# A change to a kernel

A Trainium2 kernel in Tile. Each change is traced through the code before it is run; then its result is given, and at the end why.

## The inputs

From the reference program:

~~~python
D_MODEL = 1024
BATCH = 1
SEQ = 256
DEPTH = 2
MEM_LEN = 256
HEAD_DIM = 64
EPS = 1e-6
A_WIDTH = D_MODEL // 2
A_HEADS = A_WIDTH // HEAD_DIM
MOBA_BLOCK = 256
MOBA_TOPK = 3
MOBA_QCHUNK = 64
B_HEADS = 4
B_VW = D_MODEL // 4
B_DV = B_VW // B_HEADS
B_DK = B_DV // 2
B_KW = B_HEADS * B_DK
GATE_RANK = 16
GATE_TEMP = 16.0
GLA_CHUNK = 64
M_WIDTH = D_MODEL // 4
M_HEADS = 4
M_DH = M_WIDTH // M_HEADS
IN_SPLITS = (A_WIDTH, A_WIDTH, A_WIDTH, A_WIDTH,
             B_KW, B_KW, B_VW, B_VW, GATE_RANK,
             M_WIDTH, M_WIDTH)
IN_PROJ = sum(IN_SPLITS)
N_META = 16
N_MIXERS = 2
POOL_WINDOWS = (2, 4, 8, 16)
N_POOL_GROUPS = len(POOL_WINDOWS)
POOL_GROUP = D_MODEL // N_POOL_GROUPS
DIFF_HEAD_DIM = 64
DIFF_HEADS = D_MODEL // (2 * DIFF_HEAD_DIM)
D_FF = 256 * ((8 * D_MODEL // 3 + 255) // 256)
Q_BLOCK = 128
N_POOL_LAYERS = (DEPTH + 1) // 2
N_ATTN_LAYERS = DEPTH // 2
_drawn_inputs = setup_inputs
def setup_inputs(seed=0):
    out = dict(first_inputs(seed))
    for name, value in second_inputs(seed + 1).items():
        if name != "x":
            out[name + "_2"] = value
    return out
def setup_inputs(seed=0):
    import zlib
    import numpy as np
    out = dict(_drawn_inputs(seed))
    spreads = {}
    factors = {'g_pre': 3.799,
     'g_q_moba': 8.0,
     'g_k_moba': 8.0,
     'b_gate_up': 4.244,
     'g_gla_out': 8.0,
     'g_mem': 8.0,
     'g_q_mem': 8.0,
     'g_k_mem': 8.0,
     'ffn_norm_post_2': 25.008,
     'attn_lambda_q1_2': 141.64,
     'attn_lambda_k1_2': 134.192,
     'attn_lambda_q2_2': 43.041,
     'attn_subln_2': 200.0,
     'ffn_norm_pre_2': 7.192,
     'mix_norm_pre_2': 8.0,
     'mix_norm_post_2': 8.0,
     'pool_b_2': 8.0,
     'pool_scale_2': 5.846}
    for name, (base, spread) in spreads.items():
        noise = np.random.default_rng([zlib.crc32(name.encode()), seed]).standard_normal(out[name].shape)
        drawn = base * np.exp(spread * noise) if base else spread * noise
        out[name] = __import__('jax').numpy.asarray(drawn.astype(out[name].dtype))
    for name, factor in factors.items():
        out[name] = (out[name] * factor).astype(out[name].dtype)
    return out
~~~

## The kernel

This version passes the check below. Parts that the changes do not touch are left out, as marked.

~~~python
import math
from contextlib import ExitStack, contextmanager, nullcontext
import numpy as np
import concourse.bass as bass
import concourse.tile as tile
from concourse import mybir
F32 = mybir.dt.float32
F32R = mybir.dt.float32r
U32 = mybir.dt.uint32
AF = mybir.ActivationFunctionType
OP = mybir.AluOpType
AX = mybir.AxisListType
PSUM = bass.MemoryType.PSUM
D = 1024
S = 256
KD = 8
NMETA = 16
L2 = NMETA + S
FF = 2816
KF = FF // 128
# ... lines 21 to 26 stand in the diff
C_QA, C_KA, C_VA, C_GA, C_QB, C_KB, C_VB, C_GB, C_RB, C_QM, C_GM = (
    0, 512, 1024, 1536, 2048, 2176, 2304, 2560, 2816, 2832, 3088)
def block(name, idx, k, c, w=128):
# ... lines 30 to 39 stand in the diff
    for c in cols:
        for k in range(nk):
            p += block(name, idx, k, c)
    return p
def plan_kouter(name, idx, cols, ks):
    p = []
    for k in ks:
        for c in cols:
            p += block(name, idx, k, c)
    return p
# ... lines 50 to 56 stand in the diff
GP_BD = ()
GATES = (((4, 5), (0, 1), (2, 3), (6, 7)), ((4, 5), (6, 7), (0, 1), (2, 3)))
# ... lines 59 to 77 stand in the diff
        p += plan_cols("w_in", (l,), [(C_GA + 128 * m, C_GB + 128 * (m - 4), C_GM + 128 * (m - 6))[(m > 3) + (m > 5)]
                                      for m in (a, b)], KD)
    if l == 0:
        p += plan_mem(1)
    for g in WOUT_GROUPS:
        p += plan_kouter("w_out", (l,), [128 * m for m in g], WOUT_ORDER[l])
    return p
NG = 3
def plan_ffn(i, j):
    p = []
    for k in range(KD):
        for m in range(NG):
            p += block("ffn_w1_2", (i, j), k, 128 * m)
            p += block("ffn_w3_2", (i, j), k, 128 * m)
    for m in range(NG, KF):
        p += plan_cols("ffn_w1_2", (i, j), (128 * m,), KD)
        p += plan_cols("ffn_w3_2", (i, j), (128 * m,), KD)
    p += plan_cols("ffn_w2_2", (i, j), [128 * m for m in range(KD)], KF)
    return p
def plan_pool():
    p = []
    for g in range(4):
        for k in range(2):
            p += block("pool_w_2", (0, g), k, 0, 256)
    return p
def plan_attn():
    p = plan_kouter("attn_w_qkv_2", (0,), [2048 + 128 * m for m in range(6)], range(KD))
    p += plan_cols("attn_w_qkv_2", (0,), [2048 + 128 * m for m in (6, 7)], KD)
    for m in range(8):
        p += plan_cols("attn_w_qkv_2", (0,), (128 * m, 1024 + 128 * m), KD)
# ... lines 108 to 110 left out
def full_plan():
    p, bounds = plan_first(0) + plan_first(1), []
    for q in (plan_ffn(0, 0), plan_pool(), plan_ffn(0, 1), plan_ffn(1, 0), plan_attn(), plan_ffn(1, 1)):
        p += q
        bounds.append(len(p))
    return p, bounds
def vec_names():
    v = []
    for l in range(2):
        v += [("g_pre", (l,), 8), ("g_mem", (l,), 8), ("ffn_norm_pre_2", (l, 0), 8), ("ffn_norm_pre_2", (l, 1), 8),
              ("ffn_norm_post_2", (l, 0), 8), ("ffn_norm_post_2", (l, 1), 8), ("mix_norm_pre_2", (l,), 8),
              ("mix_norm_post_2", (l,), 8), ("g_q_moba", (l,), 1), ("g_k_moba", (l,), 1), ("g_q_mem", (l,), 1),
              ("g_k_mem", (l,), 1), ("b_gate_up", (l,), 1), ("g_gla_out", (l,), 1)]
    v += [("pool_b_2", (0,), 8), ("pool_scale_2", (0,), 8), ("attn_subln_2", (0,), 1)]
    v += [(f"attn_lambda_{n}_2", (0,), 1) for n in ("q1", "k1", "q2", "k2")]
    return v
VEC = {}
NVEC = 0
for _n, _i, _w in vec_names():
    VEC[_n, _i] = NVEC
    NVEC += _w
class Kern:
    def __init__(self, tc, ctx, io):
        self.tc, self.nc, self.io, self.ctx = tc, tc.nc, io, ctx
        self.uid = 0
        nc = self.nc
# ... lines 137 to 143 stand in the diff
        self.plan, self.bounds = full_plan()
        self.deferred = None
        self.pos = 0
        self.nchunk = -(-len(self.plan) // CH)
        self.chunks = {}
        self.loaded = 0
        self.table("natural_log_exp_and_others")
        self.vec = self.const.tile([128, NVEC + 512], F32, name="vec")
        nc.sync.dma_start(self.vec, io["vecs"])
        self.h = [self.res.tile([128, L2], F32, name=f"h{k}") for k in range(KD)]
        self.xh = [self.res.tile([128, L2], F32R, name=f"xh{k}") for k in range(KD)]
        self.xl = [self.res.tile([128, L2], F32R, name=f"xl{k}") for k in range(KD)]
# ... lines 156 to 162 left out
    def nm(self, s):
        self.uid += 1
        return f"{s}_{self.uid}"
    def gv(self, name, idx, k=0, w=1):
        o = VEC[name, idx] + k
        return self.vec[:, o:o + w]
    def table(self, name):
        self.tc.keep_in_program_order(self.nc.scalar.preload_act_table_set(name))
    def load_chunk(self, n, pieces=1):
        nc = self.nc
        raw = self.wraw.tile([128, CH * 128], F32, name=self.nm("raw"), tag="raw")
# ... lines 174 to 176 left out
        hi = self.whi.tile([128, CH * 128], F32R, name=self.nm("hi"), tag="hi")
        lo = self.wlo.tile([128, CH * 128], F32R, name=self.nm("lo"), tag="lo")
        st = min(w, ST)
        for a in range(0, CH * 128, st):
            s = slice(a, a + st)
# ... lines 182 to 184 left out
    def prefetch(self, n, after=()):
        while self.loaded < min(self.nchunk, n + WB):
# ... lines 187 to 191 left out
    def take(self, n, name):
        while self.plan[self.pos] is None:
            self.pos += 1
        assert self.plan[self.pos][0] == name, (self.plan[self.pos], name)
        c, o = divmod(self.pos, CH)
        assert o + n <= CH
        if o == 0 or c not in self.chunks:
            if c in self.chunks and any(0 < b - self.pos <= DEFER for b in self.bounds):
                self.deferred = c
            else:
                self.prefetch(c)
        self.pos += n
        hi, lo = self.chunks[c]
        s = slice(128 * o, 128 * (o + n))
        return hi[:, s], lo[:, s]
    def mm3(self, out, a, b, start, stop):
        mm = self.nc.tensor.matmul
        mm(out, a[1], b[0], start=start, stop=False)
        mm(out, a[0], b[1], start=False, stop=False)
        mm(out, a[0], b[0], start=False, stop=stop)
    def mm3s(self, outs, ws, x, start, stop):
        mm = self.nc.tensor.matmul
        for out, w in zip(outs, ws):
            mm(out, w[1], x[0], start=start, stop=False)
            mm(out, w[0], x[0], start=False, stop=False)
        for out, w in zip(outs, ws):
            mm(out, w[0], x[1], start=False, stop=stop)
    @contextmanager
    def psum(self, **tags):
        with self.tc.tile_pool(name=self.nm("psum"), bufs=1, space=PSUM, reuse_waits="tile") as p:
            for t, n in tags.items():
                self.banks[t] = p, n
            yield
        for t in tags:
            del self.banks[t]
    def bank(self, tag="mm"):
        p, n = self.banks[tag]
        return p.tile([128, 512], F32, name=self.nm(tag), tag=tag, bufs=n)
    def consts(self):
        nc, c = self.nc, self.const
        t = lambda n, s, dt=F32: c.tile(s, dt, name=n)
        ms = nc.gpsimd.memset
        self.eps = t("eps", [128, 1])
        ms(self.eps, EPS)
        self.eps2 = t("eps2", [128, 1])
        ms(self.eps2, EPS * EPS)
        self.one = t("one", [128, 1])
        ms(self.one, 1.0)
        self.mean = t("mean", [128, 128])
        ms(self.mean, 1.0 / D)
        self.blk = t("blk", [128, 128])
        ms(self.blk, 0.0)
        ms(self.blk[0:64, 0:64], 1.0 / 64)
        ms(self.blk[64:128, 64:128], 1.0 / 64)
        self.mean128 = t("mean128", [128, 128])
        ms(self.mean128, 1.0 / 128)
        self.ident = t("ident", [128, 128])
        ms(self.ident, 1.0)
        nc.gpsimd.affine_select(out=self.ident, in_=self.ident, pattern=[[-1, 128]], compare_op=OP.is_equal,
                                fill=0.0, base=0, channel_multiplier=1)
    def consts_first(self, c):
# ... lines 253 to 263 stand in the diff
        self.hmask = t("hmask", [128, 256])
        ms(self.hmask, 0.0)
        for h in range(4):
            ms(self.hmask[32 * h:32 * h + 32, 64 * h:64 * h + 64], 1.0)
        self.hm4 = t("hm4", [128, 4])
        ms(self.hm4, 0.0)
        for h in range(4):
            ms(self.hm4[32 * h:32 * h + 32, h:h + 1], 1.0)
        self.lmask = {}
        for T in (32, 16, 8, 4, 2, 1):
            m = t(f"lm{T}", [128, 64 // T, T])
            ms(m, 1.0)
            nc.gpsimd.affine_select(out=m, in_=m, pattern=[[-2 * T, 64 // T], [0, T]], compare_op=OP.is_ge, fill=0.0,
                                    base=0, channel_multiplier=1)
            nc.gpsimd.affine_select(out=m, in_=m, pattern=[[2 * T, 64 // T], [0, T]], compare_op=OP.is_ge, fill=0.0,
# ... lines 279 to 281 left out
        d0 = self.t1.tile([128, 512], F32, name="d0", tag="lg", bufs=4)[:, 0:256]
        nc.gpsimd.iota(d0, pattern=[[1, 256]], base=-128, channel_multiplier=-1, allow_small_or_imprecise_dtypes=True)
        nc.gpsimd.affine_select(out=d0, in_=d0, pattern=[[-1, 256]], compare_op=OP.is_ge, fill=-BIG, base=128,
                                channel_multiplier=1)
        for h in range(8):
            nc.gpsimd.tensor_scalar(self.alibi[:, h, :], d0, 2.0 ** (-(h + 1)), None, op0=OP.mult)
    def rsqrt(self, out, src, eps, n, tmp):
        self.nc.scalar.activation(tmp, src, AF.Ln, bias=eps, scale=1.0)
        self.nc.scalar.activation(out, tmp, AF.Exp, bias=0.0, scale=-0.5)
# ... lines 291 to 293 left out
    def split_scaled(self, hi, lo, x, g):
        a = self.nc.scalar.activation(hi, x, AF.Copy, scale=g)
        return a, self.nc.vector.scalar_tensor_tensor(lo, x, g, hi.bitcast(F32), op0=OP.mult, op1=OP.subtract)
    def sumsq(self, src, pool, n, tag, eng, qtag="sq"):
        nc = self.nc
        acc = pool.tile([128, n], F32, name=self.nm("acc"), tag=tag, bufs=1)
        for k, x in enumerate(src):
            if k == 0:
                nc.scalar.activation(acc, x, AF.Square)
            else:
                q = pool.tile([128, n], F32, name=self.nm("sq"), tag=qtag, bufs=2)
                nc.scalar.activation(q, x, AF.Square)
                eng.tensor_add(acc, acc, q)
        return acc
    def first_block(self):
        tc, nc = self.tc, self.nc
        with ExitStack() as ctx:
            P = lambda **k: ctx.enter_context(tc.tile_pool(**k))
            self.c1 = P(name="c1", bufs=1)
            self.p1 = P(name="p1", bufs=1)
            self.t1 = P(name="t1", bufs=2)
            self.consts_first(self.c1)
            ctx.enter_context(self.psum(mm=3, mb=3, gl=2))
# ... lines 317 to 320 left out
    def mem_prep(self, l):
        nc, p1, t1 = self.nc, self.p1, self.t1
        self.mh, self.ml = [], []
        if l == 0:
            t = p1.tile([128, KD, S], F32, name="memt", tag="ga")
            mt = [t[:, k, :] for k in range(KD)]
            nc.sync.dma_start(t, self.io["memt"].rearrange("k p n -> p k n"))
        else:
            mt = []
            for i, (p, tag) in enumerate(((p1, "att"), (t1, "X"))):
                t = p.tile([128, 4, S], F32, name=self.nm("memt"), tag=tag, bufs=1)
                mt += [t[:, k, :] for k in range(4)]
                nc.sync.dma_start(t, self.io["memt"][4 * i:4 * i + 4].rearrange("k p n -> p k n"))
        for k, m in enumerate(mt):
            hi = p1.tile([128, S], F32R, name=self.nm("mh"), tag=f"mh{k}")
            lo = p1.tile([128, S], F32R, name=self.nm("ml"), tag=f"ml{k}")
            self.split_scaled(hi, lo, m, self.gv("g_mem", (l,), k))
            self.mh.append(hi)
            self.ml.append(lo)
            if l == 0:
                if k == 0:
                    acc = t1.tile([128, S], F32, name="macc", tag="xacc", bufs=1)
                    nc.scalar.activation(acc, m, AF.Square)
                else:
                    q = t1.tile([128, S], F32, name=self.nm("mq"), tag="hsq")
                    nc.scalar.activation(q, m, AF.Square)
                    nc.gpsimd.tensor_add(acc, acc, q)
                self.macc = acc
# ... lines 349 to 363 stand in the diff
        nc.scalar.activation(sq, src, AF.Square)
        ps = self.bank("gl")
        nc.tensor.matmul(ps[:, :S], self.blk, sq, start=True, stop=True)
# ... lines 367 to 401 stand in the diff
        nc.scalar.activation(a, x, AF.Abs)
        nc.scalar.activation(a, a, AF.Exp, bias=0.0, scale=-1.0)
        nc.scalar.activation(a, a, AF.Ln, bias=self.one, scale=1.0)
        nc.vector.scalar_tensor_tensor(a, x, 0.0, a, op0=OP.min, op1=OP.subtract)
        nc.scalar.activation(a, a, AF.Exp)
        return a
    def dense(self, name, xh, xl, n, nk, o=0):
        ps = self.bank()
        for k in range(nk):
            w = self.take(1, name)
            self.mm3(ps[:, :n], w, (xh[k][:, o:o + n], xl[k][:, o:o + n]), k == 0, k == nk - 1)
# ... lines 413 to 441 stand in the diff
        h = [t[:, NMETA:] for t in self.h]
        xh = [t[:, NMETA:] for t in self.xh]
        xl = [t[:, NMETA:] for t in self.xl]
        for k in range(KD):
# ... lines 446 to 470 stand in the diff
        kb = p1.tile([128, S], F32, name=self.nm("kb"), tag="kb")
        nc.vector.scalar_tensor_tensor(qb, pqb[:, :S], 32.0 ** -0.5, r, op0=OP.mult, op1=OP.mult)
        nc.vector.tensor_mul(kb, pkb[:, :S], r)
# ... lines 474 to 500 stand in the diff
                    ps = self.dense("w_in", xh, xl, S, KD)
                    nc.vector.tensor_mul(ga[:, m, :], ps[:, :S], r)
                    if m == ms[0]:
                        yield
                sg = self.sigmoid(ga[:, ms[0]:ms[1] + 1, :].rearrange("p m n -> p (m n)"))
                for i, m in enumerate(ms):
# ... lines 507 to 566 stand in the diff
            for steps in ((0,), (1,), (0,), (0, 1), (1,)):
                for i in steps:
                    next(mem[i], None)
                fill(more)
        for _ in more:
            pass
        if l == 0:
            self.mem_prep(1)
            for _ in self.mem_kv(1):
# ... lines 576 to 584 stand in the diff
            for n, k in enumerate(WOUT_ORDER[l]):
                for p in ps:
# ... lines 587 to 592 stand in the diff
        ps = [self.bank("mb") for _ in range(2)]
        for a, b, qs in ((0, 128, slice(0, 128)), (128, 384, slice(128, 256))):
            for e in range(2):
                nc.tensor.matmul(ps[e][:, a:b], q[R[e], qs], k[R[e], 0:b - a], start=True, stop=True)
        lgs, pts = [], []
        for e in range(2):
            lg = t1.tile([128, 512], F32, name=self.nm("lg"), tag="lg", bufs=4)
            st = t1.tile([128, 4], F32, name=self.nm("sm"), tag="sm", bufs=4)
            for t, (a, b, c) in enumerate(((0, 128, 128), (128, 384, 0))):
                nc.vector.tensor_tensor_reduce(lg[:, a:b], ps[e][:, a:b], self.alibi[:, 2 * m + e, c:256], -1.0, BIG,
                                               OP.add, OP.min, st[:, t:t + 1])
                nc.scalar.activation(lg[:, a:b], lg[:, a:b], AF.Exp, bias=st[:, t:t + 1], scale=-1.0,
                                     accum_out=st[:, 2 + t:3 + t])
            nc.vector.reciprocal(st[:, 2:4], st[:, 2:4])
            for t, (a, b) in enumerate(((0, 128), (128, 384))):
                nc.vector.tensor_scalar(lg[:, a:b], lg[:, a:b], st[:, 2 + t:3 + t], None, op0=OP.mult)
            lgs.append(lg)
        yield
        for lg in lgs:
            pt = self.bank("mb")
            for b in range(3):
                nc.tensor.transpose(pt[:, 128 * b:128 * b + 128], lg[:, 128 * b:128 * b + 128], self.ident)
            pT = t1.tile([128, 512], F32, name=self.nm("pT"), tag="pT", bufs=2)
            nc.scalar.copy(pT[:, :384], pt[:, :384])
            pts.append(pT)
        yield
        po = self.bank("gl")
        for j in range(2):
# ... lines 621 to 629 stand in the diff
        R = [slice(64 * e, 64 * e + 64) for e in range(2)]
        ps = [self.bank("mb") for _ in range(2)]
        for t in range(2):
            for e in range(2):
                nc.tensor.matmul(ps[e][:, 256 * t:256 * t + 256], q[R[e], 128 * t:128 * t + 128], k[R[e], :],
                                 start=True, stop=True)
        lgs, pts = [], []
        for e in range(2):
            st = t1.tile([128, 4], F32, name=self.nm("sm"), tag="sm", bufs=4)
            nc.vector.tensor_reduce(st[:, 0:2], ps[e].rearrange("p (t n) -> p t n", t=2), axis=AX.X, op=OP.max,
                                    negate=True)
            lg = t1.tile([128, 512], F32, name=self.nm("lg"), tag="lg", bufs=4)
            for t in range(2):
                s = slice(256 * t, 256 * t + 256)
                nc.scalar.activation(lg[:, s], ps[e][:, s], AF.Exp, bias=st[:, t:t + 1], scale=1.0,
                                     accum_out=st[:, 2 + t:3 + t])
            nc.vector.reciprocal(st[:, 2:4], st[:, 2:4])
            for t in range(2):
                s = slice(256 * t, 256 * t + 256)
                nc.vector.tensor_scalar(lg[:, s], lg[:, s], st[:, 2 + t:3 + t], None, op0=OP.mult)
            lgs.append(lg)
        yield
        for lg in lgs:
            pt = self.bank("mb")
            for j in range(2):
                for t in range(2):
                    nc.tensor.transpose(pt[:, 256 * j + 128 * t:256 * j + 128 * t + 128],
                                        lg[:, 256 * t + 128 * j:256 * t + 128 * j + 128], self.ident)
            pT = t1.tile([128, 512], F32, name=self.nm("pT"), tag="pT", bufs=2)
            nc.scalar.copy(pT, pt)
            pts.append(pT)
        yield
        po = self.bank("mb")
        for j in range(2):
# ... lines 664 to 672 stand in the diff
        T1 = lambda n, sh=[128, S], tag=None: t1.tile(sh, F32, name=self.nm(n), tag=tag or n, bufs=1)
        wg = self.vec[0:16, NVEC + 128 * l:NVEC + 128 * l + 128]
        pz = self.bank("gl")
        nc.tensor.matmul(pz[:, :S], wg, rb, start=True, stop=True)
        bg = self.gv("b_gate_up", (l,))
        az = T1("az")
        nc.scalar.activation(az, pz[:, :S], AF.Abs, bias=bg, scale=1.0)
        nc.scalar.activation(az, az, AF.Exp, bias=0.0, scale=-1.0)
        nc.scalar.activation(az, az, AF.Ln, bias=self.one, scale=1.0)
        la = T1("la")
        nc.vector.tensor_scalar(la, pz[:, :S], bg, 0.0, op0=OP.add, op1=OP.min)
        nc.vector.tensor_sub(la, la, az)
        b = T1("b")
        nc.vector.tensor_tensor_scan(b, self.reset, la, 0.0, OP.mult, OP.add)
        eb = T1("eb")
        nc.scalar.activation(eb, b, AF.Exp, bias=0.0, scale=1.0 / 16)
        qe = p1.tile([128, S], F32, name=self.nm("qe"), tag="qe")
        nc.vector.tensor_mul(qe, qb, eb)
        b4 = b.rearrange("p (c t) -> p c t", c=4)
        kd = T1("kd", tag="az")
        nc.vector.tensor_sub(kd.rearrange("p (c t) -> p c t", c=4), b4, b4[:, :, 63:64].to_broadcast([128, 4, 64]))
        nc.scalar.activation(kd, kd, AF.Exp, bias=0.0, scale=-1.0 / 16)
        nc.vector.tensor_mul(kd, kd, kb)
        pt = self.bank("gl")
        for t in range(2):
            nc.tensor.transpose(pt[:, 128 * t:128 * t + 128], kd[:, 128 * t:128 * t + 128], self.ident)
# ... lines 699 to 701 left out
        for c in range(3):
            rows = slice(64 * (c % 2), 64 * (c % 2) + 64)
            pu = self.bank("gl")
            nc.tensor.matmul(pu[:, :S], kT[rows, c // 2, :], vb[rows, c // 2, :], start=True, stop=True)
            s = p1.tile([128, S], F32, name=self.nm("st"), tag=f"st{c}")
            nc.vector.tensor_mul(s, pu[:, :S], self.hmask)
            if c:
                nc.vector.scalar_tensor_tensor(s, st[-1], eb[:, 64 * c + 63:64 * c + 64], s, op0=OP.mult, op1=OP.add)
            st.append(s)
        yield
        TS = (32, 16, 8, 4, 2, 1)
        X = T1("X", [128, 6, S])
        for n, T in enumerate(TS):
            bb = b.rearrange("p (c t) -> p c t", t=2 * T)
            nc.vector.tensor_sub(X[:, n, :].rearrange("p (c t) -> p c t", t=2 * T), bb,
                                 bb[:, :, T - 1:T].to_broadcast([128, S // (2 * T), 2 * T]))
        Xf = X.rearrange("p n t -> p (n t)")
        nc.scalar.activation(Xf, Xf, AF.Abs)
        nc.scalar.activation(Xf, Xf, AF.Exp, bias=0.0, scale=-1.0 / 16)
        yield
        prod = T1("prod", tag="qkr")
        nc.gpsimd.tensor_mul(prod, qb, kb)
        pd = self.bank("gl")
# ... lines 725 to 728 left out
        att = p1.tile([128, 8, 128], F32, name=self.nm("att"), tag="att")
        for g in range(8):
            nc.scalar.activation(att[:, g, :], self.ident, AF.Copy, scale=dc[:, g:g + 1])
        def prepare(n):
            T = TS[n]
            v = X[:, n, :].rearrange("p (c u t) -> p c u t", u=2, t=T)
            for u, src in ((0, kb), (1, qb)):
                (nc.gpsimd if u in GP_MUL else nc.vector).tensor_mul(
                    v[:, :, u, :], v[:, :, u, :], src.rearrange("p (c u t) -> p c u t", u=2, t=T)[:, :, u, :])
            bd = t1.tile([128, 4, S // 2], F32, name=self.nm("bd"), tag="lg", bufs=4)
            (nc.gpsimd if n in GP_BD else nc.vector).tensor_tensor(
                bd.rearrange("p h (c t) -> p h c t", t=T),
                v[:, None, :, 1, :].to_broadcast([128, 4, S // (2 * T), T]),
                self.hm4[:, :, None, None].to_broadcast([128, 4, S // (2 * T), T]), op=OP.mult)
            return bd
        def finish(n, bd):
            T = TS[n]
            ps = self.bank("gl")
            for t in range(2):
                nc.tensor.matmul(ps[:, 256 * t:256 * t + 256], X[:, n, 128 * t:128 * t + 128],
                                 bd[:, :, 64 * t:64 * t + 64], start=True, stop=True)
            nc.vector.copy_predicated(
                att.rearrange("p g (c u t) -> p g c u t", u=2, t=T)[:, :, :, 1, :],
                self.lmask[T].bitcast(U32)[:, None, :, :].to_broadcast([128, 8, 64 // T, T]),
# ... lines 753 to 780 left out
    def rsq(self, out, src, eps, tmp):
        self.nc.scalar.activation(tmp, src, AF.Ln, bias=eps, scale=1.0)
        self.nc.scalar.activation(out, tmp, AF.Exp, bias=0.0, scale=-0.5)
    def boundary(self, fg, pss, g, after, lo=0, cols=False):
        nc, t2 = self.nc, self.t2
        R = lambda t: t[:, lo:]
        W = lambda nme, b=1: t2.tile([128, L2], F32, name=self.nm(nme), tag=nme, bufs=b)
        s, tmp = W("s"), W("ms")
        self.rsq(R(s), pss[:, lo:L2], self.eps, R(tmp))
        acc = W("acc")
        for k in range(KD):
# ... lines 792 to 794 left out
            add = nc.vector.tensor_add(R(h), R(h), R(fg[k])) if k == 0 else add
# ... lines 796 to 810 left out
    def token_scale(self, acc, after, lo=0, cols=False):
# ... lines 812 to 814 left out
        tmp = t2.tile([128, L2], F32, name=self.nm("rt"), tag="ms")
        if cols:
            rc = t2.tile([128, 4], F32, name=self.nm("rc"), tag="rc")
# ... lines 818 to 829 left out
    def branch_out(self, ps, m, gpost, c, lo, st, bias=None, direct=1):
        nc, t2 = self.nc, self.t2
        W = lambda nme, b=1: t2.tile([128, L2], F32, name=self.nm(nme), tag=nme, bufs=b)
        R = lambda t: t[:, lo:]
# ... lines 834 to 838 left out
        else:
            scale, b, sg, bg = bias
# ... lines 841 to 846 left out
            nc.gpsimd.tensor_add(R(st["acc"]), R(st["acc"]), R(q))
# ... lines 848 to 855 left out
    def ffn(self, i, j, scale, lo=0):
# ... lines 857 to 859 left out
        with self.psum(mm=7), self.tc.tile_pool(name=self.nm("ffn"), bufs=1, reuse_waits="tile") as fp:
            fh = [fp.tile([128, L2], F32R, name=self.nm("fh"), tag=f"fh{m}") for m in range(KF)]
            fl = [fp.tile([128, L2], F32R, name=self.nm("fl"), tag=f"fl{m}") for m in range(KF)]
            X = [(self.xh[k][:, lo:], self.xl[k][:, lo:]) for k in range(KD)]
            def act(m, pa, pb):
                W = lambda nme: t2.tile([128, L2], F32, name=self.nm(nme), tag=nme, bufs=2)[:, lo:]
# ... lines 866 to 879 left out
            for m in range(NG, KF):
                pa = self.dense("ffn_w1_2", self.xh, self.xl, n, KD, lo)
                pb = self.dense("ffn_w3_2", self.xh, self.xl, n, KD, lo)
# ... lines 883 to 889 left out
    def pool_mixer(self, scale):
        nc, t2 = self.nc, self.t2
        rc = scale()
        st = {}
        with self.psum(mm=7), self.tc.tile_pool(name="poolp", bufs=1, reuse_waits="tile") as pp:
# ... lines 895 to 932 left out
            for m in range(KD):
# ... lines 934 to 936 left out
                nc.tensor.matmul(ps[:, 16:160], zt[:, 0, f], m1[:, g, :], start=True, stop=False,
                                 skip_group_check=True)
                nc.tensor.matmul(ps[:, 0:32], zt[0:16, 2, f], m0[:, g, :], start=False, stop=False,
                                 skip_group_check=True)
                nc.tensor.matmul(ps[:, 144:272], zt[:, 1, f], m1[:, g, 0:128], start=False, stop=True,
                                 skip_group_check=True)
# ... lines 943 to 946 left out
    def diff_attention(self, scale):
        nc, t2 = self.nc, self.t2
        st_out = {}
        with self.psum(mm=3, at=4), self.tc.tile_pool(name="dap", bufs=1, reuse_waits="tile") as dp, \
                self.tc.tile_pool(name="dat", bufs=2, reuse_waits="tile") as dt:
            cm = dp.tile([128, L2], F32, name="cm")
            nc.gpsimd.memset(cm, 0.0)
            nc.gpsimd.affine_select(out=cm[:, 144:], in_=cm[:, 144:], pattern=[[-1, 128]], compare_op=OP.is_ge,
                                    fill=-BIG, base=0, channel_multiplier=1)
# ... lines 956 to 971 left out
            X = [(self.xh[k], self.xl[k]) for k in range(KD)]
# ... lines 973 to 994 left out
            def head(m):
# ... lines 996 to 1006 left out
                for a, b, qs in ((0, 144, slice(0, 128)), (144, 416, slice(128, 256))):
                    for c in range(2):
                        rows = slice(64 * c, 64 * c + 64)
# ... lines 1010 to 1042 left out
                sq = dt.tile([128, S], F32, name=self.nm("sq"), tag="dsq")
# ... lines 1044 to 1065 left out
            heads = [head(m) for m in range(8)]
# ... lines 1067 to 1077 left out
    def second_block(self):
        nc, tc = self.nc, self.tc
        with ExitStack() as ctx:
            self.t2 = ctx.enter_context(tc.tile_pool(name="t2", bufs=1, reuse_waits="tile"))
# ... lines 1082 to 1086 left out
            acc = self.sumsq(self.h, t2, L2, "acc", nc.gpsimd)
# ... lines 1088 to 1113 left out
def pack(inputs):
    A = {n: np.asarray(v) for n, v in inputs.items()}
    plan, _ = full_plan()
# ... lines 1117 to 1155 left out
~~~

## The check

Each version is built for the chip and then run in the instruction-level simulator with its race detector on. The run must end, and the outputs must be finite and agree with the reference within bounds. A version can fail by a data race, a semaphore race, a deadlock, NaN or inf, wrong values, a read of memory that it has not written, or a refusal by the build. The simulator fills memory that was never written with NaN and refuses most reads of bytes that still belong to an earlier tile. Tile gives a tile its slot at its first write; tiles of one tag take their slots in the order in which the code first writes them, while other ready work may be reordered; a deadlock over slots is found when the kernel is built.

## Change 1, to the kernel above

~~~diff
--- before.py
+++ after.py
@@ -21,6 +21,7 @@
 EPS = 1e-6
 CH = 8
 WB = 6
+RB = 4
 ST = 1024
 BIG = 1e30
 LAMBDA_INIT = 0.8 - 0.6 * math.exp(-0.3)
@@ -30,10 +31,13 @@
     return [(name, idx, 128 * k, c + 128 * n) for n in range(w // 128)]
 def plan_in(l):
     p = []
-    for k in range(KD):
-        p += block("w_in", (l,), k, C_VB, 256)
-        p += block("w_in", (l,), k, C_QB)
-        p += block("w_in", (l,), k, C_KB)
+    for k in range(0, KD, 2):
+        for j in (k, k + 1):
+            p += block("w_in", (l,), j, C_VB, 256)
+            p += block("w_in", (l,), j, C_QM, 256)
+        for j in (k, k + 1):
+            p += block("w_in", (l,), j, C_QB)
+            p += block("w_in", (l,), j, C_KB)
     return p
 def plan_cols(name, idx, cols, nk):
     p = []
@@ -50,7 +54,7 @@
 WOUT_ORDER = ((4, 5, 0, 1, 2, 3, 6, 7), (4, 5, 6, 7, 0, 1, 2, 3))
 GLA_HEAD = 0
 BP = ()
-STATS_K = 5
+STATS_K = 4
 DEFER = 12
 AFTER_K = 3
 GP_MUL = ()
@@ -59,19 +63,15 @@
 WOUT_GROUPS = ((0, 1, 2), (3, 4, 5), (6, 7))
 WO_GROUPS = ((0, 1, 2), (3, 4, 5, 6), (7,))
 def plan_mem(l):
-    p = plan_cols("w_mem_kv", (l,), (0, 128), KD)
+    p = []
     for k in range(KD):
-        p += block("w_mem_kv", (l,), k, 256, 256)
+        p += block("w_mem_kv", (l,), k, 0, 512)
     return p
 def plan_first(l):
     p = plan_in(l)
-    qm = plan_cols("w_in", (l,), [C_QM + 128 * m for m in range(2)], KD)
-    p += qm if l else []
-    p += plan_cols("w_in", (l,), [C_KA + 128 * m for m in range(4)], KD)
-    p += plan_cols("w_in", (l,), [C_QA + 128 * m for m in range(4)], KD)
-    p += [] if l else qm
-    for k in range(KD):
-        p += block("w_in", (l,), k, C_VA, 512)
+    for c in (C_KA, C_QA, C_VA):
+        for k in range(KD):
+            p += block("w_in", (l,), k, c, 512)
     if l == 0:
         p += plan_mem(0)
     for a, b in GATES[l]:
@@ -137,7 +137,7 @@
         P = lambda **k: ctx.enter_context(tc.tile_pool(**k))
         self.const = P(name="const", bufs=1)
         self.res = P(name="res", bufs=1)
-        self.wraw = P(name="wraw", bufs=WB)
+        self.wraw = P(name="wraw", bufs=RB)
         self.whi = P(name="whi", bufs=WB)
         self.wlo = P(name="wlo", bufs=WB)
         self.banks = {}
@@ -253,11 +253,6 @@
         nc = self.nc
         t = lambda n, s, dt=F32: c.tile(s, dt, name=n)
         ms = nc.gpsimd.memset
-        self.hsel = t("hsel", [128, 4, 8])
-        ms(self.hsel, 0.0)
-        for j in range(4):
-            for e in range(2):
-                ms(self.hsel[64 * e:64 * e + 64, j, 2 * j + e:2 * j + e + 1], 1.0 / 64)
         self.reset = t("reset", [128, 256])
         ms(self.reset, 1.0)
         ms(self.reset.rearrange("p (c t) -> p c t", c=4)[:, :, 0:1], 0.0)
@@ -349,15 +344,19 @@
     def stats(self, acc, r, rc):
         nc, t1 = self.nc, self.t1
         ps = self.bank("mb")
-        nc.tensor.matmul(ps[:, :S], self.mean, acc, start=True, stop=True)
+        if r is not None:
+            nc.tensor.matmul(ps[:, :S], self.mean, acc, start=True, stop=True)
         for t in range(2):
             nc.tensor.matmul(ps[:, S + 2 * t:S + 2 * t + 2], acc[:, 128 * t:128 * t + 128], self.mean[:, 0:2],
                              start=True, stop=True)
         tmp = t1.tile([128, S + 4], F32, name=self.nm("st"), tag="st", bufs=1)
-        nc.scalar.activation(tmp, ps[:, :S + 4], AF.Ln, bias=self.eps, scale=1.0)
-        nc.scalar.activation(r, tmp[:, :S], AF.Exp, bias=0.0, scale=-0.5)
-        nc.scalar.activation(rc, tmp[:, S:].rearrange("p (t two) -> p t two", two=2)[:, :, 0], AF.Exp, bias=0.0,
-                             scale=-0.5)
+        o = 0 if r is not None else S
+        nc.scalar.activation(tmp[:, o:], ps[:, o:S + 4], AF.Ln, bias=self.eps, scale=1.0)
+        if r is not None:
+            nc.scalar.activation(r, tmp[:, :S], AF.Exp, bias=0.0, scale=-0.5)
+        nc.scalar.activation(rc[:, 0:2], tmp[:, S:].rearrange("p (t two) -> p t two", two=2)[:, :, 0], AF.Exp,
+                             bias=0.0, scale=-0.5)
+        nc.vector.tensor_scalar(rc[:, 2:4], rc[:, 0:2], 0.125, None, op0=OP.mult)
     def headnorm(self, dst, src, g):
         nc, t1 = self.nc, self.t1
         sq = t1.tile([128, S], F32, name=self.nm("hsq"), tag="hsq")
@@ -367,35 +366,44 @@
         rr = t1.tile([128, S], F32, name=self.nm("hrr"), tag="hrr")
         self.rsqrt(rr, ps[:, :S], self.eps, S, sq)
         nc.vector.scalar_tensor_tensor(dst, src, g, rr, op0=OP.mult, op1=OP.mult)
-    def group_norm(self, tiles, gains):
+    def rows(self, name, x, w, tag="mm"):
+        ps = [self.bank(tag) for _ in range(2)]
+        for k in range(KD):
+            wk = self.take(w, name)
+            for t in range(2):
+                ts = slice(128 * t, 128 * t + 128)
+                self.mm3(ps[t][:, :128 * w], [p[k][:, ts] for p in x], wk, k == 0, k == KD - 1)
+            if k % 2 and k < KD - 1:
+                yield
+        yield ps
+    def row_norm(self, src, n, r, r8):
         nc, t1 = self.nc, self.t1
-        n = len(tiles)
-        ps = self.bank("mb")
-        for j, x in enumerate(tiles):
-            sq = t1.tile([128, S], F32, name=self.nm("gsq"), tag="hsq")
-            nc.scalar.activation(sq, x, AF.Square)
-            for t in range(2):
-                nc.tensor.matmul(ps[:, 8 * t:8 * t + 8], sq[:, 128 * t:128 * t + 128], self.hsel[:, j, :],
-                                 start=j == 0 and t == 0, stop=j == n - 1, skip_group_check=True)
-        v = ps[:, 0:16]
-        y = t1.tile([128, 16], F32, name=self.nm("gy"), tag="gy")
-        a = t1.tile([128, 16], F32, name=self.nm("gn"), tag="gn")
-        self.rsqrt(y, v, self.eps, S, a)
+        w = 64 * n
+        sq = t1.tile([128, 512], F32, name=self.nm("rsq"), tag="xn", bufs=3)[:, :w]
+        nc.scalar.activation(sq, src, AF.Square, scale=r8)
+        v, y, a = (t1.tile([128, 8], F32, name=self.nm(q), tag=q)[:, :n] for q in ("rv", "ry", "ra"))
+        heads = lambda z: z.rearrange("p (h d) -> p h d", h=n)
+        nc.vector.tensor_reduce(v, heads(sq), axis=AX.X, op=OP.add)
+        self.rsqrt(y, v, self.eps, n, a)
         nc.vector.tensor_mul(a, y, y)
         nc.vector.scalar_tensor_tensor(a, v, EPS, a, op0=OP.add, op1=OP.mult)
         nc.vector.scalar_tensor_tensor(y, a, -3.0, y, op0=OP.add, op1=OP.mult)
-        y3 = y.rearrange("p (t h) -> p t h", t=2)
-        for j, (x, g) in enumerate(zip(tiles, gains)):
-            if j % 2 == 0:
-                pb = self.bank("mb")
-                yx = t1.tile([128, 2, 4, 64], F32, name=self.nm("yx"), tag="lg", bufs=4)
-                nc.scalar.activation(yx, y3[:, :, 2 * j:2 * j + 4][:, :, :, None].to_broadcast([128, 2, 4, 64]), AF.Copy,
-                                     scale=-0.5)
-            o = S * (j % 2)
-            for t in range(2):
-                nc.tensor.transpose(pb[:, o + 128 * t:o + 128 * t + 128],
-                                    yx[:, t, 2 * (j % 2):2 * (j % 2) + 2, :].rearrange("p h n -> p (h n)"), self.ident)
-            nc.vector.scalar_tensor_tensor(x, x, g, pb[:, o:o + S], op0=OP.mult, op1=OP.mult)
+        xn = t1.tile([128, 512], F32, name=self.nm("xn"), tag="xn", bufs=3)[:, :w]
+        nc.vector.scalar_tensor_tensor(heads(xn), heads(src), r, y[:, :, None].to_broadcast([128, n, 64]),
+                                       op0=OP.mult, op1=OP.mult)
+        return xn
+    def features(self, xn, n, g, name, tag, bufs=1):
+        nc, out = self.nc, []
+        for j in range(0, n, 2):
+            pb = self.bank(tag)
+            for i in range(2):
+                for t in range(2):
+                    o = 256 * i + 128 * t
+                    nc.tensor.transpose(pb[:, o:o + 128], xn[t][:, 128 * (j + i):128 * (j + i) + 128], self.ident)
+            f = self.p1.tile([128, 512], F32, name=self.nm(name), tag=f"{name}{j // 2}", bufs=bufs)
+            nc.scalar.activation(f, pb, AF.Copy, scale=g)
+            out += [f[:, 0:S], f[:, S:]]
+        return out
     def sigmoid(self, x):
         nc = self.nc
         a = self.t1.tile([128, 2 * S], F32, name=self.nm("sl"), tag="sl", bufs=1)
@@ -413,29 +421,20 @@
         return ps
     def mem_kv(self, l):
         nc, p1, t1 = self.nc, self.p1, self.t1
-        mk = []
         if l == 0:
-            self.rmem = p1.tile([128, S], F32, name="rmem")
-            self.rmemc = p1.tile([128, 2], F32, name="rmemc")
-            self.stats(self.macc, self.rmem, self.rmemc)
-        for m in range(2):
-            ps = self.dense("w_mem_kv", self.mh, self.ml, S, KD)
-            d = p1.tile([128, S], F32, name=self.nm("mk"), tag=f"mk{m}", bufs=2)
-            nc.vector.tensor_mul(d, ps[:, :S], self.rmem)
-            mk.append(d)
-            yield
-        pmv = [self.bank(), self.bank()]
-        for k in range(KD):
-            wv = self.take(2, "w_mem_kv")
-            for t in range(2):
-                ts = slice(128 * t, 128 * t + 128)
-                self.mm3(pmv[t][:, :S], (self.mh[k][:, ts], self.ml[k][:, ts]), wv, k == 0, k == KD - 1)
-            if k % 2 and k < KD - 1:
+            self.rmem = p1.tile([128, 4], F32, name="rmem")
+            self.stats(self.macc, None, self.rmem)
+        for ps in self.rows("w_mem_kv", (self.mh, self.ml), 4):
+            if ps is None:
                 yield
         mv = p1.tile([128, 2, S], F32, name=self.nm("mv"), tag="mv", bufs=2)
+        xn = []
         for t in range(2):
-            nc.scalar.activation(mv[:, t, :], pmv[t][:, :S], AF.Copy, scale=self.rmemc[:, t:t + 1])
-        self.memkv = mk, mv
+            nc.scalar.activation(mv[:, t, :], ps[t][:, S:], AF.Copy, scale=self.rmem[:, t:t + 1])
+            xn.append(self.row_norm(ps[t][:, :S], 4, self.rmem[:, t:t + 1], self.rmem[:, 2 + t:3 + t]))
+        gk = p1.tile([128, 1], F32, name=self.nm("gkm"), tag="gkm", bufs=2)
+        nc.vector.tensor_scalar(gk, self.gv("g_k_mem", (l,)), -0.0625, None, op0=OP.mult)
+        self.memkv = self.features(xn, 2, gk, "mk", "mb", 2), mv
         yield
     def first_layer(self, l):
         nc, p1, t1 = self.nc, self.p1, self.t1
@@ -446,25 +445,26 @@
             self.split_scaled(xh[k], xl[k], h[k], self.gv("g_pre", (l,), k))
         acc = self.sumsq(h, t1, S, "xacc", nc.gpsimd if l else nc.vector, "hsq")
         r = p1.tile([128, S], F32, name=self.nm("r"), tag="r")
-        rc = p1.tile([128, 2], F32, name=self.nm("rc"), tag="rc")
-        gk8 = p1.tile([128, 2], F32, name=self.nm("gk8"), tag="gk8")
-        nc.vector.tensor_scalar(gk8[:, 0:1], self.gv("g_k_moba", (l,)), 0.125, None, op0=OP.mult)
-        nc.vector.tensor_scalar(gk8[:, 1:2], self.gv("g_k_mem", (l,)), 0.125, None, op0=OP.mult)
+        rc = p1.tile([128, 4], F32, name=self.nm("rc"), tag="rc")
+        gains = p1.tile([128, 3], F32, name=self.nm("gains"), tag="gains")
+        for i, (g, c) in enumerate((("g_k_moba", -0.0625), ("g_q_moba", -0.5), ("g_q_mem", -0.5))):
+            nc.vector.tensor_scalar(gains[:, i:i + 1], self.gv(g, (l,)), c, None, op0=OP.mult)
         wrb = [t1.tile([128, 128], F32R, name=self.nm("wrb"), tag=f"wrb{i}", bufs=1) for i in range(2)]
         self.split(wrb[0], wrb[1], self.vec[:, NVEC + 256 + 128 * l:NVEC + 384 + 128 * l])
         prb, pqb, pkb = self.bank(), self.bank(), self.bank()
         pvb = [self.bank("gl"), self.bank("gl")]
-        for k in range(KD):
-            x = (xh[k], xl[k])
-            if k == STATS_K:
+        for k2 in range(0, KD, 2):
+            if k2 == STATS_K:
                 self.stats(acc, r, rc)
-            self.mm3(prb[0:16, :S], [w[:, 16 * k:16 * k + 16] for w in wrb], x, k == 0, k == KD - 1)
-            wv = self.take(2, "w_in")
-            for t in range(2):
-                ts = slice(128 * t, 128 * t + 128)
-                self.mm3(pvb[t][:, :S], (xh[k][:, ts], xl[k][:, ts]), wv, k == 0, k == KD - 1)
-            self.mm3(pqb[:, :S], self.take(1, "w_in"), x, k == 0, k == KD - 1)
-            self.mm3(pkb[:, :S], self.take(1, "w_in"), x, k == 0, k == KD - 1)
+            for k in (k2, k2 + 1):
+                self.mm3(prb[0:16, :S], [w[:, 16 * k:16 * k + 16] for w in wrb], (xh[k], xl[k]), k == 0, k == KD - 1)
+                wv = self.take(4, "w_in")
+                for t in range(2):
+                    ts = slice(128 * t, 128 * t + 128)
+                    self.mm3(pvb[t], (xh[k][:, ts], xl[k][:, ts]), wv, k == 0, k == KD - 1)
+            for k in (k2, k2 + 1):
+                for p in (pqb, pkb):
+                    self.mm3(p[:, :S], self.take(1, "w_in"), (xh[k], xl[k]), k == 0, k == KD - 1)
         rb = t1.tile([128, S], F32, name=self.nm("rb"), tag="qkr", bufs=1)[0:16, :]
         nc.vector.tensor_mul(rb, prb[0:16, :S], r[0:16, :])
         qb = p1.tile([128, S], F32, name=self.nm("qb"), tag="qb")
@@ -474,27 +474,19 @@
         vb = p1.tile([128, 2, S], F32, name=self.nm("vb"), tag="vb")
         for t in range(2):
             nc.scalar.activation(vb[:, t, :], pvb[t][:, :S], AF.Copy, scale=rc[:, t:t + 1])
+        qmr = p1.tile([128, 2, S], F32, name=self.nm("qmr"), tag="qmr")
+        for t in range(2):
+            nc.vector.tensor_scalar(qmr[:, t, :], pvb[t][:, S:], rc[:, t:t + 1], None, op0=OP.mult)
         gla = self.gla(l, rb, qb, kb, vb)
         for _ in range(GLA_HEAD):
             next(gla)
-        def head(out, tag):
-            ps = self.dense("w_in", xh, xl, S, KD)
-            x = p1.tile([128, S], F32, name=self.nm(tag), tag=f"{tag}{len(out)}")
-            nc.vector.tensor_mul(x, ps[:, :S], r)
-            out.append(x)
-            next(gla, None)
-        def values():
-            pva = [self.bank(), self.bank()]
-            for k in range(KD):
-                wv = self.take(4, "w_in")
-                for t in range(2):
-                    ts = slice(128 * t, 128 * t + 128)
-                    self.mm3(pva[t], (xh[k][:, ts], xl[k][:, ts]), wv, k == 0, k == KD - 1)
-                if k % 2 and k < KD - 1:
-                    yield
-            for t in range(2):
-                nc.scalar.activation(va[:, t, :], pva[t], AF.Copy, scale=rc[:, t:t + 1])
-            yield
+        def project(tag="mm"):
+            for ps in self.rows("w_in", (xh, xl), 4, tag):
+                next(gla, None)
+            return ps
+        def heads(ps, i, name, tag):
+            xn = [self.row_norm(ps[t], 8, rc[:, t:t + 1], rc[:, 2 + t:3 + t]) for t in range(2)]
+            return self.features(xn, 4, gains[:, i:i + 1], name, tag)
         def gates():
             for ms in GATES[l]:
                 for m in ms:
@@ -507,60 +499,47 @@
                     nc.gpsimd.tensor_mul(src[m], src[m], ga[:, m, :])
                     nc.vector.tensor_mul(src[m], src[m], sg[:, S * i:S * i + S])
                 yield
-        def mem_norm():
+        def mem_pairs():
             mk, mv = self.memkv
-            self.group_norm(mk + qm, [gk8[:, 1:2]] * 2 + [self.gv("g_q_mem", (l,))] * 2)
+            qm = self.features([self.row_norm(qmr[:, t, :], 4, 1.0, 0.125) for t in range(2)], 2, gains[:, 2:3], "qm",
+                               "mb")
             return [self.mem_pair(m, qm[m], mk[m], mv, src) for m in range(2)]
         src = [None] * 8
-        ka, qa, qm = [], [], []
-        if l:
-            for _ in range(2):
-                head(qm, "qm")
-            mem = mem_norm()
-            for steps in ((), (0,), (1,), (0,)):
-                for i in steps:
-                    next(mem[i])
-                head(ka, "ka")
-            for i in (0, 1):
-                next(mem[i], None)
-        else:
-            for _ in range(4):
-                head(ka, "ka")
-        self.group_norm(ka, [gk8[:, 0:1]] * 4)
+        mem = mem_pairs() if l else []
+        steps = [(0,), (1,), (0,), (0, 1), (1,)]
+        def mem_step():
+            for i in steps.pop(0) if mem and steps else ():
+                next(mem[i])
+        ka = heads(project(), 0, "ka", "mm")
+        mem_step()
         if l == 0:
             self.mem_prep(0)
-        for m in range(4):
-            head(qa, "qa")
-            if l and m == 0:
-                next(mem[1], None)
-        self.group_norm(qa, [self.gv("g_q_moba", (l,))] * 4)
-        if l == 0:
-            for _ in range(2):
-                head(qm, "qm")
+        mem_step()
+        qa = heads(project("mb"), 1, "qa", "mb")
+        mem_step()
+        mem_step()
+        vps = project()
+        mem_step()
+        va = p1.tile([128, 2, 512], F32, name=self.nm("va"), tag="va")
+        for t in range(2):
+            nc.scalar.activation(va[:, t, :], vps[t], AF.Copy, scale=rc[:, t:t + 1])
         for _ in gla:
             pass
         src[4:6] = self.gla_out
         ga = p1.tile([128, 8, S], F32, name=self.nm("ga"), tag="ga") if l else None
-        va = p1.tile([128, 2, 512], F32, name=self.nm("va"), tag="va")
         def fill(gen, n=1):
             for _ in range(n):
                 next(gen, None)
         moba = [self.moba_pair(m, qa[m], ka[m], va, src) for m in range(4)]
-        work = values()
-        fill(work, 2)
-        if l == 0:
-            more = self.mem_kv(0)
-        else:
-            more = gates()
+        more = gates() if l else self.mem_kv(0)
         for steps in ((0,), (1,), (0,), (2, 0, 1), (3, 1, 2), (2, 3), (3,)):
             for i in steps:
                 next(moba[i], None)
-            if next(work, 1):
-                fill(more)
+            fill(more)
         if l == 0:
             for _ in more:
                 pass
-            mem = mem_norm()
+            mem = mem_pairs()
             ga = p1.tile([128, 8, S], F32, name=self.nm("ga"), tag="ga")
             more = gates()
             fill(more, 2)
@@ -576,9 +555,14 @@
                 pass
         ch, cl = [None] * 8, [None] * 8
         for n, m in enumerate(WOUT_ORDER[l]):
-            tags = (f"mh{m}", f"ml{m}") if l or n > 3 else (f"ka{n}", ("st0", "st1", "st2", "qe")[n])
-            ch[m] = p1.tile([128, S], F32R, name=self.nm("ch"), tag=tags[0])
-            cl[m] = p1.tile([128, S], F32R, name=self.nm("cl"), tag=tags[1])
+            if l or n > 3:
+                ch[m] = p1.tile([128, S], F32R, name=self.nm("ch"), tag=f"mh{m}")
+                cl[m] = p1.tile([128, S], F32R, name=self.nm("cl"), tag=f"ml{m}")
+            else:
+                if n % 2 == 0:
+                    c = p1.tile([128, 2 * S], F32R, name=self.nm("ch"), tag=f"qa{n // 2}")
+                ch[m] = c[:, S * (n % 2):S * (n % 2) + S]
+                cl[m] = p1.tile([128, S], F32R, name=self.nm("cl"), tag=("st0", "st1", "st2", "qe")[n])
             self.split(ch[m], cl[m], src[m])
         for g in WOUT_GROUPS:
             ps = [self.bank("mm" if g[0] == 0 else "mb") for _ in g]
@@ -587,6 +571,15 @@
                     self.mm3(p[:, :S], self.take(1, "w_out"), (ch[k], cl[k]), n == 0, n == KD - 1)
             for m, p in zip(g, ps):
                 nc.vector.tensor_add(h[m], h[m], p[:, :S])
+    def beside(self, out, m, other, name, tag):
+        if out[other] is None:
+            both = self.p1.tile([128, 2 * S], F32, name=self.nm(name), tag=tag)
+            self.both = getattr(self, "both", {})
+            self.both[name, other] = both[:, S:]
+            out[m] = both[:, 0:S]
+        else:
+            out[m] = self.both[name, m]
+        return out[m]
     def moba_pair(self, m, q, k, va, out):
         nc, p1, t1 = self.nc, self.p1, self.t1
         R = [slice(64 * e, 64 * e + 64) for e in range(2)]
@@ -621,9 +614,8 @@
             for e in range(2):
                 nc.tensor.matmul(po[R[e], 128 * j:256], va[:, j, 64 * (2 * m + e):64 * (2 * m + e) + 64],
                                  pts[e][:, 256 * j:256 + 128 * j], start=j == 0, stop=j == 1)
-        o = p1.tile([128, S], F32, name=self.nm("oa"), tag=f"qa{m}")
+        o = self.beside(out, m, m ^ 1, "oa", f"ka{m // 2}")
         nc.scalar.copy(o, po[:, :S])
-        out[m] = o
         yield
     def mem_pair(self, m, q, k, mv, out):
         nc, p1, t1 = self.nc, self.p1, self.t1
@@ -664,9 +656,8 @@
             for e in range(2):
                 nc.tensor.matmul(po[R[e], 0:256], mv[:, j, 64 * (2 * m + e):64 * (2 * m + e) + 64],
                                  pts[e][:, 256 * j:256 * j + 256], start=j == 0, stop=j == 1)
-        o = p1.tile([128, S], F32, name=self.nm("om"), tag=f"qm{m}")
+        o = self.beside(out, 6 + m, 7 - m, "om", "qm0")
         nc.scalar.copy(o, po[:, :S])
-        out[6 + m] = o
         yield
     def gla(self, l, rb, qb, kb, vb):
         nc, p1, t1 = self.nc, self.p1, self.t1
~~~

### Trace

1. Hunks in order.
- `RB = 4`; `wraw` goes from 6 to 4 slots.
- `plan_in` is reordered in k pairs and now carries C_QM; `plan_mem` and `plan_first` become k-outer blocks of 512.
- `STATS_K` goes from 5 to 4; `hsel` is removed.
- `stats` accepts `r=None` and writes `rc[:, 2:4]`.
- `group_norm` is replaced by `rows`, `row_norm` (t1 tags xn, rv, ry, ra) and `features` (p1 tags ka0/1, qa0/1, qm0, mk0).
- `mem_kv` is rewritten, with `rmem` now [128,4].
- `first_layer`: `pvb` uses full banks, `qmr` is new, and projections and memory steps are re-sequenced.
- Output tags move: ch to qa0/1, oa to ka0/1, om to qm0, through `beside`.

2. Does `take` still meet the plan order and the chunk bound `o + n <= CH`? A k pair yields V2,QM2 twice (8 blocks), then QB,KB twice (4).
- Pair 0: `take(4)` at 0 and 4, single takes at 8..11.
- Pair 1: `take(4)` at 12 (o=4) and 16 (o=0), singles at 20..23.
- Pair 3 ends at 48.
- KA, QA and VA take 32 each, always at o=0 or 4, ending at 144; memory 0 runs to 176; gates take 64, to 240; memory 1 to 272; w_out to 336, which is 42 chunks exactly.

Layer 1 therefore starts aligned. The code consumes ka, qa, va, `mem_kv(0)`, gates, `mem_kv(1)`, w_out in that order. The orders agree.

3. Can the raw ring of 4 stall a prefetch of 6 chunks? Raw chunk 4 waits for the split of chunk 0, which needs only its hi and lo slots. Chunk n+6's hi slot waits for matmuls on chunk n, in `first_block` already written in the code when `prefetch` is called. No printed line closes a cycle. The bodies of `load_chunk` and `prefetch` are partly left out.

4. PSUM in the opening loop: three mm banks hold `prb, pqb, pkb`, two gl banks hold `pvb`, and `stats` takes an mb bank. `self.mm3(pvb[t], ..., wv, ...)` writes 512 fp32 columns, which is exactly the one-bank limit the Trainium skill states in its PSUM page. Columns 0:256 feed `vb` and 256:512 feed `qmr`. With k2 = 0,2,4,6, `k2 == STATS_K` fires at 4, so `rc` and `r` are written before their readers.

5. `stats(self.macc, None, self.rmem)`: does anything read unwritten bank columns? The two small matmuls write S..S+3, and o = S makes the Ln read `ps[:, S:S + 4]` into `tmp[:, S:]`. The Exp reads columns S and S+2. All four `rmem` columns are written. `macc` comes from `mem_prep(0)`, called after ka and before `mem_kv(0)`.

6. Arithmetic of `row_norm`. Square with scale r/8, summed over 64, gives the mean of (x·r)². With y≈(v+EPS)^-0.5, `(a - 3) * y` gives −2 times the refined value. Gains −0.5 for queries and −0.0625 = −0.5·0.125 for keys restore sign and scale. `qmr` is already scaled by rc, and its call passes 1.0 and 0.125. Memory keys use −0.0625 as well.

The vector instruction reads `heads(src)` from PSUM and y from SBUF: one PSUM tensor, legal by that same PSUM page.

7. `features` layout: transposing tokens block t, feature block j+i, lands at 256i+128t, so `f[:, 0:S]` is pair j over 256 tokens. For n=4, j is 0 and 2, reaching xn columns 384:512. For n=2 only j=0, reaching 256, the xn width there. The gain is per feature partition after the transpose, as it must be.

8. Slots of xn (3): sq0→0, xn0→1, sq1→2, xn1→0 once sq0 has been reduced. `features` then frees xn0 and xn1. There is no yield between `row_norm` and `features`, so no other caller intervenes. No wait points forward.

9. Layer 1 lg slots look tighter. `mem_step` (0,) and (1,) fill four "lg" slots before `project("mb")`, whose `next(gla)` calls may write `bd` under the same tag. Can this deadlock? `bd` waits for the transposes of mem 0. Those need an mb bank, written after the qa rows and their `pb` banks. The qa chain uses mm3, xn and mb, none of which depends on `bd`. Ready work may overtake the blocked `bd` write, so there is no cycle. In the other direction, a `bd` live across a yield is freed by `finish`, which needs only a gl bank. Where the later yields of `gla` fall is left out.

10. Generator counts. `rows` yields at k=1,3,5 and once with ps. `mem_kv` passes the None yields through and continues on the last one. Memory steps (0),(1),(0),(0,1),(1) give three nexts each, matching the three yields of `mem_pair`. All five `mem_step` calls occur before `for steps in` rebinds the closed-over name `steps`. pT (2): the (0,1) step consumes pair 0's before pair 1 writes its own.

11. Gates now fill at every moba step. In layer 1, next 6 multiplies src[0], src[1] after step 6; moba 0 finishes at step 4 and moba 1 at step 5. src[6], src[7] are used at next 4, and both memory pairs ended earlier. src[2], src[3] are used in the closing `for _ in more`. In layer 0, `fill(more, 2)` plus five reaches next 7; src[6] and src[7] are used at next 8, after both memory pairs.

12. Tag reuse: `both` under ka0 is first written at moba 0's third step (step 4), and the last reader of ka0's tile, moba 1's first step, is at step 2. For ka1, moba 2 ends at step 6, moba 3 begins at step 5. qm0: the output is first written in (0,1), after pair 1's logits. `beside` stores key (name, other), and the second call looks up (name, m), which is the same pair. In layer 1 `src` is fresh, so `both` is rebuilt. ch under qa0/qa1 comes after all moba reads, as two halves of 512 columns; mk0 has two buffers for the two layers.

13. Space per partition: raw −8192, hsel −128, rmem about −1 KiB; qmr +2048, xn +6144, the rest tens of bytes. The net is about −1.1 KiB. ka, qa, qm and mk keep their bytes.

14. Weighing: no fault was found. The riskiest access is the paired output tile taking the slot of keys or queries, closed by the step tuple `(2, 0, 1)`, which follows `(1,)`. Residual doubt sits in left-out lines of `gla` and `prefetch`. The forecast is that the version passes.

Verdict before the run: it passes the check (chance of passing: 88 in 100).

### Result

The version passed the check.

## Why change 1 passed

A near version deadlocked:

~~~text
DeadlockException: Deadlock detected!
Tile rsq_585_2732 (needed by I-2733, InstActivation from kernel.py::383) is waiting for a slot of tag 'pT' of pool 't1' (bufs=2); all of that tag's slots are held by pT_582_2723, pT_584_2730.
Tile sl_708_3297 (needed by I-3298, InstActivation from kernel.py::410) is waiting for a slot of tag 'sl' of pool 't1' (bufs=1); all of that tag's slots are held by sl_681_3161.
Tile hi_743_3455 (needed by I-3457, InstTensorCopy from kernel.py::182) is waiting for a slot of tag 'hi' of pool 'whi' (bufs=6); all of that tag's slots are held by hi_679_3132, hi_696_3217, hi_706_3268, hi_713_3317, hi_717_3349, hi_740_3425.
[cut]
~~~

From that version to this one (the hunks that bear on the fault; 4 others are left out):

~~~diff
--- before.py
+++ after.py
@@ -380,5 +380,5 @@
         nc, t1 = self.nc, self.t1
         w = 64 * n
-        sq = t1.tile([128, 512], F32, name=self.nm("rsq"), tag="pT", bufs=2)[:, :w]
+        sq = t1.tile([128, 512], F32, name=self.nm("rsq"), tag="xn", bufs=3)[:, :w]
         nc.scalar.activation(sq, src, AF.Square, scale=r8)
         v, y, a = (t1.tile([128, 8], F32, name=self.nm(q), tag=q)[:, :n] for q in ("rv", "ry", "ra"))
@@ -389,5 +389,5 @@
         nc.vector.scalar_tensor_tensor(a, v, EPS, a, op0=OP.add, op1=OP.mult)
         nc.vector.scalar_tensor_tensor(y, a, -3.0, y, op0=OP.add, op1=OP.mult)
-        xn = t1.tile([128, 512], F32, name=self.nm("xn"), tag="lg", bufs=4)[:, :w]
+        xn = t1.tile([128, 512], F32, name=self.nm("xn"), tag="xn", bufs=3)[:, :w]
         nc.vector.scalar_tensor_tensor(heads(xn), heads(src), r, y[:, :, None].to_broadcast([128, n, 64]),
                                        op0=OP.mult, op1=OP.mult)
@@ -511,13 +511,11 @@
             for i in steps.pop(0) if mem and steps else ():
                 next(mem[i])
-        kps = project()
-        mem_step()
-        ka = heads(kps, 0, "ka", "mm")
+        ka = heads(project(), 0, "ka", "mm")
         mem_step()
         if l == 0:
             self.mem_prep(0)
-        qps = project("mb")
         mem_step()
-        qa = heads(qps, 1, "qa", "mb")
+        qa = heads(project("mb"), 1, "qa", "mb")
+        mem_step()
         mem_step()
         vps = project()
~~~

The row-norm scratch could most easily have broken, because in the near version it shared a slot ring with generators parked at a `yield`. In the near version `sq` had `tag="pT", bufs=2`, and layer 1 ran `qps = project("mb")`, `mem_step()`, then `heads(qps, ...)`. That third `mem_step()` is memory pair 0's second step, which writes both of its `pT` tiles and yields.

The message names `rsq_585_2732` waiting on `pT_582_2723` and `pT_584_2730`. The consecutive names fit that call; in `mem_kv` an `mv` name would come between. The layer is therefore inferred; the message does not print it.

Those tiles are freed only by the `po` matmuls of the next step. `po` is an `mb` bank, first written after the `mb` banks `pb` of `features`; `pb` needs `xn`, and `xn` needs `sq`. Tile gives one tag's tiles their slots in code order, so the cycle closes. The `sl` and `hi` waits are likely downstream.

Now `tag="xn", bufs=3` holds both `sq` and `xn`, with no `yield` between `row_norm` and `features`, and `qa = heads(project("mb"), ...)` precedes the second step of pair 0. Either line alone removes this edge on paper; neither alone was run.

On a chip. No chip run of this version is shown, and a pass in the simulator leaves that open.

The trace in hindsight. The forecast was right. Step 8 decided it: the private ring of three is filled and drained without a yield, so no parked generator holds a slot. Step 10 added that pair 0's `pT` tiles are consumed before pair 1 writes its own, and step 9 that pair 0's transposes come after the `pb` banks.



Steps 3 and 9 rested partly on left-out lines of `load_chunk`, `prefetch` and `gla`. The pass settles those doubts for the build and the simulator only: four raw slots with six chunks prefetched, and `bd` sharing `lg` with the memory pairs, close no cycle.

To carry over. When scratch in a helper takes a tag that generators hold across a `yield`, check whether the step freeing those slots needs a bank whose turn comes after the helper's own tiles.
